# A change to a kernel

A Trainium2 kernel in Tile. Each change is traced through the code before it is run; then its result is given, and at the end why.

## The inputs

From the reference program:

~~~python
D_MODEL = 1024
BATCH = 1
SEQ = 2048
DEPTH = 1
GRID_W = 64
CTX_LEN = 256
N_DIR = 2
CONV_W = 4
EPS = 1e-6
D_MIX = D_MODEL
D_FF = 4 * D_MODEL
GDN_HD = 64
GDN_WIDTH = 3 * D_MODEL // 8
GDN_HEADS = GDN_WIDTH // GDN_HD
GDN_CHUNK = 64
LRU_WIDTH = D_MODEL // 4
LRU_BLOCKS = 4
LRU_BW = LRU_WIDTH // LRU_BLOCKS
LRU_C = 8.0
RWKV_WIDTH = D_MIX - GDN_WIDTH - LRU_WIDTH
RWKV_HD = 64
RWKV_HEADS = RWKV_WIDTH // RWKV_HD
RWKV_DECAY_RANK = 64
RWKV_A_RANK = 64
RWKV_G_RANK = 128
RWKV_GN_EPS = 6.4e-4
RWKV_SIZES = (RWKV_WIDTH, RWKV_WIDTH, RWKV_WIDTH, N_DIR * RWKV_DECAY_RANK, N_DIR * RWKV_A_RANK, RWKV_G_RANK)
RWKV_IN = sum(RWKV_SIZES)
IN_SIZES = (3 * GDN_WIDTH, GDN_WIDTH, N_DIR * GDN_HEADS, N_DIR * GDN_HEADS, LRU_WIDTH, LRU_WIDTH, RWKV_IN)
D_IN = sum(IN_SIZES)
kernel_name = "hybrid_gdn_rglru_rwkv7_prefix_dit"
F32 = jnp.float32
_first_inputs = setup_inputs
_narrow_inputs = setup_inputs
~~~

The reference program's inputs, by name, type and shape:

~~~text
x: float32 [1, 2048, 1024]
c: float32 [1, 1024]
ctx: float32 [1, 256, 1024]
c_ctx: float32 [1024]
ada_w: float32 [1, 1024, 6144]
ada_b: float32 [1, 6144]
norm_mix_pre: float32 [1, 1024]
norm_mix_post: float32 [1, 1024]
norm_ffn_pre: float32 [1, 1024]
norm_ffn_post: float32 [1, 1024]
w_in: float32 [1, 1024, 3608]
gdn_conv: float32 [1, 4, 1152]
gdn_a_log: float32 [1, 2, 6]
gdn_dt_bias: float32 [1, 2, 6]
gdn_norm: float32 [1, 64]
lru_conv: float32 [1, 4, 256]
lru_conv_b: float32 [1, 256]
lru_wa: float32 [1, 2, 4, 64, 64]
lru_ba: float32 [1, 2, 256]
lru_wx: float32 [1, 2, 4, 64, 64]
lru_bx: float32 [1, 2, 256]
lru_lambda: float32 [1, 2, 256]
rwkv_mu: float32 [1, 1536]
rwkv_w0: float32 [1, 2, 384]
rwkv_w_up: float32 [1, 2, 64, 384]
rwkv_a0: float32 [1, 2, 384]
rwkv_a_up: float32 [1, 2, 64, 384]
rwkv_g_up: float32 [1, 128, 384]
rwkv_k_k: float32 [1, 384]
rwkv_k_a: float32 [1, 384]
rwkv_r_k: float32 [1, 6, 64]
rwkv_gn_w: float32 [1, 384]
rwkv_gn_b: float32 [1, 384]
w_out: float32 [1, 1024, 1024]
ffn_up: float32 [1, 1024, 4096]
ffn_down: float32 [1, 4096, 1024]
~~~

## The kernel

This version passes the check below. Parts that the changes do not touch are left out, as marked.

~~~python
from contextlib import ExitStack
from itertools import chain, zip_longest
import concourse.bass as bass
import concourse.tile as tile
from concourse import mybir
F32 = mybir.dt.float32
F32R = mybir.dt.float32r
AF = mybir.ActivationFunctionType
ALU = mybir.AluOpType
PSUM = bass.MemoryType.PSUM
DRAM = bass.MemoryType.DRAM
ADD, SUB, MUL = ALU.add, ALU.subtract, ALU.mult
D = 1024
KD = 8
SEQ = 2048
CTX = 256
T = SEQ + CTX
NP = 9
PW = 260
# ... lines 20 to 27 left out
NCH = T // 64
# ... lines 29 to 58 left out
class K:
    def __init__(self, tc, d, es):
        self.tc, self.nc, self.d = tc, tc.nc, d
        nc = self.nc
        self.V, self.A, self.G, self.PE, self.S = nc.vector, nc.scalar, nc.gpsimd, nc.tensor, nc.sync
        self.const = es.enter_context(tc.tile_pool(name="const", bufs=1))
        self.cols = {}
        self.tables = self.section = None
        self.inside = []
        c = self.const
        self.ident = c.tile([128, 128], F32, name="ident")
        self.G.memset(self.ident, 0.0)
        self.G.affine_select(self.ident, self.ident, pattern=[[-1, 128]], compare_op=ALU.not_equal,
                             fill=1.0, base=0, channel_multiplier=1)
        self.ones2 = c.tile([128, 128], F32, name="ones2")
        self.G.memset(self.ones2, 0.0)
        self.G.memset(self.ones2[0:64, 0:64], 1.0)
        self.G.memset(self.ones2[64:128, 64:128], 1.0)
        self.ones = c.tile([128, 128], F32, name="ones")
        self.G.memset(self.ones, 1.0)
        self.flip = c.tile([128, 128], F32, name="flip")
        self.G.memset(self.flip, 0.0)
        for h in (slice(0, 64), slice(64, 128)):
            self.G.affine_select(self.flip[h, h], self.flip[h, h], pattern=[[1, 64]], compare_op=ALU.not_equal,
                                 fill=1.0, base=-63, channel_multiplier=1)
        self.params()
# ... lines 85 to 90 left out
    def act(self, out, in_, f, scale=1.0, bias=None, acc=None):
        kw = {}
        if bias is not None:
            kw["bias"] = self.col(bias)[0:out.shape[0]] if isinstance(bias, float) else bias
        if acc is not None:
            kw["accum_out"] = acc
        r = self.A.activation(out=out, in_=in_, func=f, scale=scale, **kw)
        if f in TABLED and self.section is not None:
            self.after(r.ins, self.section)
            self.inside.append(r.ins)
        return r
# ... lines 102 to 104 left out
    def table(self, name):
        if name == self.tables:
            return
        r = self.A.preload_act_table_set(name).ins
        for i in self.inside:
            self.after(r, i)
        self.tables, self.section, self.inside = name, r, []
    def tt(self, e, out, a, b, op):
        return e.tensor_tensor(out=out, in0=a, in1=b, op=op)
# ... lines 114 to 117 left out
    def stt(self, out, a, s, b, op0, op1):
        return self.V.scalar_tensor_tensor(out=out, in0=a, scalar=s, in1=b, op0=op0, op1=op1)
    def mm(self, out, l, r, start=True, stop=True):
        self.last = self.PE.matmul(out, l, r, start=start, stop=stop).ins
    def params(self):
        d, S, tc = self.d, self.S, self.tc
# ... lines 124 to 127 left out
        self.pc = {}
        with tc.tile_pool(name="par", bufs=1) as p, tc.tile_pool(name="parp", bufs=2, space=PSUM) as pp:
            for nm, rows in (("A", rowsA), ("B", rowsB)):
                n = sum(r for _, r in rows) + (1 if nm == "B" else 0)
                raw = p.tile([128, 128], F32, name=f"raw{nm}")
# ... lines 133 to 135 left out
                for k, r in rows:
                    src = d[k]
# ... lines 138 to 151 left out
def ada_load(k, wp, j, hf):
    w = wp.tile([128, KD, 512], F32, name="adawt")
    c0 = j * D + hf * 512
    k.S.dma_start(out=w, in_=k.d["ada_w"][0, :, c0:c0 + 512].rearrange("(k p) f -> p k f", p=128))
# ... lines 156 to 158 left out
    for kk in range(1, KD):
# ... lines 160 to 163 left out
def ada_first(k):
# ... lines 165 to 167 left out
    for j, nm in enumerate(("c", "c_ctx")):
        k.act(th[:, j], k.pc[nm], AF.Tanh, scale=0.5)
        k.ts(k.V, th[:, j], th[:, j], 0.5, MUL, 0.5, ADD)
        k.tt(k.V, k.cs[:, j], th[:, j], k.pc[nm], MUL)
    k.sc = c.tile([128, 2, KD], F32, name="sc")
    k.sh = c.tile([128, 2, KD], F32, name="sh")
    with tc.tile_pool(name="adaw", bufs=3) as wp, tc.tile_pool(name="adaa", bufs=2) as p, \
            tc.tile_pool(name="adap", bufs=2, space=PSUM) as pp:
        for j, o in ((1, k.sc), (0, k.sh)):
            a = [p.tile([128, D], F32, name=f"adaacc{i}") for i in range(2)]
            for hf in range(2):
                w = ada_load(k, wp, j, hf)
                f = slice(512 * hf, 512 * hf + 512)
                ada_sum(k, a[0][:, f], w, k.cs[:, 0])
                for kk in range(KD):
                    t = a[1][:, f] if kk == 0 else p.tile([128, 512], F32, name="adat", bufs=3)
                    k.act(t, w[:, kk, :], AF.Copy, scale=k.cs[:, 1, kk:kk + 1])
                    if kk > 0:
                        k.tt(k.G, a[1][:, f], a[1][:, f], t, ADD)
            for i in range(2):
                ps = pp.tile([128, KD], F32, name="adaps")
                ada_col(k, ps, a[i])
                k.tt(k.V, o[:, i], ps, k.pc["ada_b"][:, 8 * j:8 * j + 8], ADD)
    for i in range(2):
        k.stt(k.sc[:, i], k.sc[:, i], 1.0, k.pc["norm_mix_pre"], ADD, MUL)
def ada_rest(k, p, wp, pp):
    d, V = k.d, k.V
    mc = p.tile([128, 2, KD], F32, name="mc")
    for i, (j, gain, dst) in enumerate(((4, None, None), (3, None, None), (2, "norm_mix_post", "gp2"),
# ... lines 197 to 201 left out
        if i < 2:
            ps = pp.tile([128, 512], F32, name="adarps", tag="sm")
            ada_col(k, ps, acc)
            k.tt(V, mc[:, i], ps[:, 0:KD], k.pc["ada_b"][:, 8 * j:8 * j + 8], ADD)
            if i == 0:
                k.stt(mc[:, 0], mc[:, 0], 1.0, k.pc["norm_ffn_pre"], ADD, MUL)
            else:
                k.S.dma_start(out=d["modc"], in_=mc)
        else:
            br = p.tile([128, D], F32, name="br")
            gr = p.tile([128, D], F32, name="gr")
            k.S.dma_start(out=br, in_=d["ada_b"][0:1, j * D:(j + 1) * D].to_broadcast([128, D]))
            k.S.dma_start(out=gr, in_=d[gain][0:1, :].to_broadcast([128, D]))
            for hf in range(2):
                s = slice(512 * hf, 512 * hf + 512)
                ps = pp.tile([128, 512], F32, name="adarps", tag="sm")
                k.mm(ps, k.ones, acc[:, s])
                k.tt(V, br[:, s], ps, br[:, s], ADD)
                k.tt(V, br[:, s], br[:, s], gr[:, s], MUL)
            k.S.dma_start(out=d[dst], in_=br)
class NormT:
    def __init__(self, k, es, tag, bufs=2):
        self.k = k
        tc = k.tc
        self.x = es.enter_context(tc.tile_pool(name=tag + "x", bufs=bufs + 1))
        self.w = es.enter_context(tc.tile_pool(name=tag + "w", bufs=bufs))
        self.ps = es.enter_context(tc.tile_pool(name=tag + "p", bufs=4, space=PSUM))
    def rstd(self, out, ss, n, eps):
        k = self.k
        k.table("natural_log_exp_and_others")
        k.act(out, ss, AF.Ln, scale=1.0 / n, bias=eps)
        k.act(out, out, AF.Exp, scale=-0.5)
    def piece(self, xt, sc, sh):
        k = self.k
        xs = []
        for i in range(2):
# ... lines 238 to 244 left out
            xs.append(x)
        h = self.w.tile([128, KD, 256], F32, name="nh")
        for q in range(4):
            ps = self.ps.tile([128, 2, 256], F32, name="nps")
            for a in range(2):
                for i in range(2):
                    kk = 2 * q + a
                    k.PE.transpose(ps[:, a, 128 * i:128 * i + 128], xs[i][:, 128 * kk:128 * kk + 128], k.ident)
            for a in range(2):
                kk = 2 * q + a
                if a == 0:
                    k.act(h[:, kk, :], ps[:, a, :], AF.Identity, scale=sc[:, kk:kk + 1], bias=sh[:, kk:kk + 1])
                else:
                    k.ts(k.V, h[:, kk, :], ps[:, a, :], sc[:, kk:kk + 1], MUL, sh[:, kk:kk + 1], ADD)
        return h
    def split(self, h):
        k = self.k
        hi = self.w.tile([128, KD, 256], F32R, name="nhi")
        lo = self.w.tile([128, KD, 256], F32R, name="nlo")
        k.V.tensor_copy(hi, h)
        k.tt(k.G, lo, h, hi, SUB)
        return hi, lo
def make_h(k, es):
    d, tc = k.d, k.tc
    if True:
        nt = NormT(k, es, "mh")
        z = es.enter_context(tc.tile_pool(name="mhz", bufs=1))
        zf = z.tile([128, KD, 4], F32, name="zf")
        k.G.memset(zf, 0.0)
        k.S.dma_start(out=d["ht"][:, :, 0:2], in_=zf[:, :, 0:2])
        k.S.dma_start(out=d["ht"][:, :, 258:261], in_=zf[:, :, 0:3])
        k.S.dma_start(out=d["ht"][:, :, 2309:2312], in_=zf[:, :, 0:3])
        for p in (1, 2, 0, 7, 8, 3, 6, 4, 5):
            xt = []
            for i in range(2):
                t = nt.x.tile([128, D], F32, name="mhx")
                src = d["ctx"][0, 128 * i:128 * i + 128, :] if p == 0 else \
                    d["x"][0, 256 * (p - 1) + 128 * i:256 * (p - 1) + 128 * i + 128, :]
                k.S.dma_start(out=t, in_=src)
                xt.append(t)
            j = 1 if p == 0 else 0
            h = nt.piece(xt, k.sc[:, j], k.sh[:, j])
# ... lines 287 to 293 stand in the diff
        self.hp = es.enter_context(tc.tile_pool(name=tag + "h", bufs=hb))
        self.pp = es.enter_context(tc.tile_pool(name=tag + "p", bufs=psb, space=PSUM))
        self.nw = 0
    def weight(self, i, c0, m):
        k = self.k
        raw = self.raw.tile([128, KD, 128], F32, name="wraw", tag="raw")
        k.S.dma_start(out=raw[:, :, 0:m], in_=k.d["w_in"][0, :, c0:c0 + m].rearrange("(k p) f -> p k f", p=128))
        hi = self.w.tile([128, KD, m], F32R, name=f"whi{i}")
        lo = self.w.tile([128, KD, m], F32R, name=f"wlo{i}")
        k.A.copy(hi, raw[:, :, 0:m])
        k.tt(k.V if i % 2 == 0 else k.G, lo, raw[:, :, 0:m], hi, SUB)
# ... lines 305 to 309 left out
    def passes(self, sets):
        self.weights(sets[0])
        ahead = self.load(0)
        for s, cols in enumerate(sets):
            more = sets[s + 1] if s + 1 < len(sets) else ()
            for i in range(len(sets[s - 1]) if s else len(cols), len(cols)):
                self.weight(i, *cols[i])
            for p in range(NP):
                h = ahead
                if p + 1 < NP or more:
                    ahead = self.load((p + 1) % NP)
                self.coming = more if p + 1 == NP else ()
                yield s, p, h
    def load(self, p):
        k = self.k
        out = []
# ... lines 326 to 337 stand in the diff
        ps = self.pp.tile([128, 512], F32, name="proj")
# ... lines 339 to 347 stand in the diff
        if f < len(self.coming):
            self.weight(f, *self.coming[f])
        return ps
    def feat(self, f, h, a=0, b=PW):
        return drain(self.parts(f, h, a, b))
def drain(parts):
    while True:
        try:
            next(parts)
        except StopIteration as e:
            return e.value
def rsq(k, out, ps, scale, eps):
    k.act(out, ps, AF.Ln, scale=scale, bias=eps)
    k.act(out, out, AF.Exp, scale=-0.5)
def to_rows(k, pool, work, dst, src, tags=("rows0", "rows1")):
    n = [work.tile([128, 4, 192], F32, name=f"rows{i}", tag=tags[i], bufs=1) for i in range(2)]
    for c2 in range(2):
        ps = pool.tile([128, 2, 192], F32, name="nps", tag="sm")
        for cc in range(2):
            c = 2 * c2 + cc
            for pr in range(3):
                for par in range(2):
                    h, o = HALF[par], HALF[1 - par]
                    k.mm(ps[o, cc, 64 * pr:64 * pr + 64], src(h, pr, c), k.ident[h, h])
        (k.A.copy if c2 == 0 else k.V.tensor_copy)(n[0][:, 2 * c2:2 * c2 + 2, :], ps)
    for c2 in range(2):
        ps = pool.tile([128, 2, 192], F32, name="nps", tag="sm")
        k.mm(ps, k.flip, n[0][:, 2 * c2:2 * c2 + 2, :])
        (k.V.tensor_copy if c2 == 0 else k.A.copy)(n[1][:, 2 * c2:2 * c2 + 2, :], ps)
    for i in range(2):
        for to in dst(i):
            k.S.dma_start(out=to, in_=n[i])
def gdn_features(k, es):
# ... lines 381 to 392 stand in the diff
        for a, b in ((0, 2), (2, 3)):
            ps = sm.tile([128, 2, 256], F32, name="gssq", tag="sm")
            for j in range(a, b):
                k.mm(ps[:, j - a, :], k.ones2, sq[:, j, :])
            k.act(sq[:, a:b, :], ps[:, 0:b - a, :], AF.Ln, scale=scale, bias=scale * 1e-6)
        k.act(sq, sq, AF.Exp, scale=-0.5)
        k.tt(V, y, y, sq, MUL)
        yr = w.tile([128, 3, 256], F32, name="gyr", bufs=1)
        V.tensor_copy(c4(yr), c4(y)[:, :, :, ::-1])
        for dd, v in enumerate((y, yr)):
            for j in range(3):
                k.S.dma_start(out=d["kq"][dd, :, 4 * p:4 * p + 4, s, j, :],
# ... lines 405 to 409 left out
    before = None
    tiles = lambda c: [(c + 128 * j, 128) for j in range(3)]
    for s, p, h in pj.passes([tiles(GW) + [(C_BA, 24)], tiles(0), tiles(2 * GW)]):
        y = w.tile([128, 3, 256], F32, name="gy")
        f0 = (3, 0, 6)[s]
        for j in range(3):
            ps = yield from pj.parts(j, h)
            k.act(y[:, j, :], ps[:, 0:256], AF.Copy, scale=cw[:, f0 + j:f0 + j + 1])
            for tap in range(1, 4):
                k.stt(y[:, j, :], ps[:, tap:tap + 256], cw[:, 9 * tap + f0 + j:9 * tap + f0 + j + 1], y[:, j, :], MUL, ADD)
            yield
        if s == 0:
            ps = yield from pj.parts(3, h, 2, 258)
# ... lines 423 to 425 left out
        if before:
            yield from normed(*before)
            before = None
        if s == 1 and p > 0:
            next(gt, None)
        k.table("silu_and_others")
        k.act(y, y, AF.Silu)
        if s < 2:
            sq = w.tile([128, 3, 256], F32, name="gsq", bufs=1)
# ... lines 435 to 439 left out
def lru_features(k, es):
    d, tc, V, A, G = k.d, k.tc, k.V, k.A, k.G
    rec = Lru(k, es)
    with ExitStack() as e2:
        pj = Proj(k, e2, "z")
# ... lines 445 to 447 left out
        for s, p, h in pj.passes(sets):
            for i, (c, _) in enumerate(sets[s]):
# ... lines 450 to 452 left out
                ps = yield from pj.parts(i, h, 2, 258)
                if c < C_LX:
                    z = w.tile([128, 256], F32, name="z")
                    k.table("silu_and_others")
# ... lines 457 to 460 left out
                else:
                    k.table("exp_and_others")
                    rec.gate(p, j, ps)
                yield
    with ExitStack() as e2:
        aw = e2.enter_context(tc.tile_pool(name="adarw", bufs=2))
        ap = e2.enter_context(tc.tile_pool(name="adar", bufs=1))
        pp = e2.enter_context(tc.tile_pool(name="lp", bufs=2, space=PSUM))
        yield from ada_rest(k, ap, aw, pp)
    with ExitStack() as e2:
        yield from rec.run(e2)
    yield from rec.finish()
    with ExitStack() as e2:
        yield from rwkv_out(k, e2)
def rwkv_out(k, es):
    d, tc, V, A, G, pc = k.d, k.tc, k.V, k.A, k.G, k.pc
    w = es.enter_context(tc.tile_pool(name="ro", bufs=2))
    pp = es.enter_context(tc.tile_pool(name="rop", bufs=2, space=PSUM))
    k.table("natural_log_exp_and_others")
    for p in range(NP - 1):
        t = slice(256 * p, 256 * p + 256)
        o, o2, bv, rg = [w.tile([128, 3, 256], F32, name=n) for n in ("ro0", "ro1", "robv", "rorg")]
        for x, src in ((o, d["yo"][0]), (o2, d["yo"][1]), (bv, d["bv"]), (rg, d["rg"])):
            k.S.dma_start(out=x, in_=src[:, :, t])
        k.tt(G, o, o, o2, ADD)
        for a, b in ((0, 2), (2, 3)):
            ps = pp.tile([128, 2, 256], F32, name="rops")
            for j in range(a, b):
                k.mm(ps[:, j - a, :], k.ones2, o[:, j, :])
            k.stt(o[:, a:b, :], ps[:, 0:b - a, :], -1.0 / 64, o[:, a:b, :], MUL, ADD)
        yield
        k.act(o2, o, AF.Square)
        for a, b in ((0, 2), (2, 3)):
            ps = pp.tile([128, 2, 256], F32, name="rops")
            for j in range(a, b):
                k.mm(ps[:, j - a, :], k.ones2, o2[:, j, :])
            rsq(k, o2[:, a:b, :], ps[:, 0:b - a, :], 1.0 / 64, 6.4e-4)
        k.tt(V, o2, o2, o, MUL)
        for j in range(3):
            k.ts(V, o2[:, j, :], o2[:, j, :], pc["rwkv_gn_w"][:, j:j + 1], MUL, pc["rwkv_gn_b"][:, j:j + 1], ADD)
        k.tt(G, o2, o2, bv, ADD)
        k.tt(G, o2, o2, rg, MUL)
        k.S.dma_start(out=d["ro"][:, :, t], in_=o2)
        yield
def gates(k, es):
    d, tc, V, A, G = k.d, k.tc, k.V, k.A, k.G
    p = es.enter_context(tc.tile_pool(name="gt", bufs=1))
    def col(name, dd):
        t = p.tile([54, 1], F32, name=f"{name}{dd}")
        k.S.dma_start(out=t, in_=d[name][0, dd, :].rearrange("(h o) -> h o", o=1).unsqueeze(1).to_broadcast([6, 9, 1]))
# ... lines 511 to 516 left out
        k.S.dma_start(out=d["gb"][a, dd].rearrange("h (n t) -> (h n) t", t=256), in_=x)
    msk = p.tile([54, 16, 16], F32, name="msk")
    G.memset(msk, 1.0)
    for dd in range(2):
        b = p.tile([54, 256], F32, name="b", tag=("gsps", "c")[dd])
        k.S.dma_start(out=b, in_=d["ba"][6 * dd:6 * dd + 6, :].rearrange("h (n t) -> (h n) t", t=256))
# ... lines 523 to 526 left out
    for dd in range(2):
# ... lines 528 to 531 left out
        k.S.dma_start(out=x, in_=d["ba"][12 + 6 * dd:18 + 6 * dd, :].rearrange("h (n t) -> (h n) t", t=256))
# ... lines 533 to 553 left out
        pre = p.tile([54, 4, 4], F32, name="pre")
# ... lines 555 to 569 left out
def rwkv_sweep(k, pj):
    d, tc, V, A, G = k.d, k.tc, k.V, k.A, k.G
    pc = k.pc
    with ExitStack() as es:
        c1 = es.enter_context(tc.tile_pool(name="rc", bufs=1))
# ... lines 575 to 596 left out
        for nm in ("rwkv_w_up", "rwkv_a_up", "rwkv_g_up"):
            up = c1.tile([128, RW], F32, name=nm)
            src = d[nm][0]
# ... lines 600 to 610 left out
        ahead = pj.load(order[0])
        for i, p in enumerate(order):
            h = ahead
            if i + 1 < NP:
                ahead = pj.load(order[i + 1])
# ... lines 616 to 636 left out
            kk = w.tile([128, 3, 256], F32, name="kk")
# ... lines 638 to 655 left out
            for dd in range(2):
                pk = w.tile([128, 4, 3, 4, 64], F32, name="pk")
                c = w.tile([128, 3, 256], F32, name="c")
                e3 = w.tile([128, 3, 256], F32, name="e3")
                lw = w.tile([128, 3, 256], F32, name="lw")
# ... lines 661 to 705 left out
def front(k):
    ada_first(k)
    with ExitStack() as es:
        pj = Proj(k, es, "r", psb=3)
# ... lines 710 to 714 left out
    V = k.V
# ... lines 716 to 719 left out
    k.act(e, e, AF.Exp, scale=-1.0)
# ... lines 721 to 731 left out
class Lru:
    def __init__(self, k, es):
        self.k, tc = k, k.tc
        self.w = es.enter_context(tc.tile_pool(name="lw", bufs=1))
        self.x = []
        for j in range(2):
            lx = self.w.tile([128, HPAD], F32, name=f"lx{j}")
            for s in (slice(0, 2), slice(258, 261), slice(2309, 2312)):
                k.G.memset(lx[:, s], 0.0)
            self.x.append(lx)
    def put(self, p, j, ps):
        if p == 0:
            self.k.A.copy(self.x[j][:, 2:258], ps[:, 0:256])
        else:
            self.k.A.copy(self.x[j][:, 261:261 + SEQ].rearrange("p (w r) -> p r w", r=ROWS)[:, 4 * p - 4:4 * p, :],
                          ps[:, 0:256].rearrange("p (r w) -> p r w", w=GRID_W))
    def gate(self, p, j, ps):
# ... lines 749 to 753 left out
        k.act(u, u, AF.Tanh, scale=0.7978845608028654)
        k.stt(u, u, 1.0, ps[:, 0:256], ADD, MUL)
        k.S.dma_start(out=k.d["gg"][:, j, 256 * p - 256:256 * p], in_=u)
    def run(self, es):
        k, w = self.k, self.w
        d, tc, V, A, G, pc = k.d, k.tc, k.V, k.A, k.G, k.pc
        toks = [(0, CTX)] + [(CTX + 512 * i, 512) for i in range(4)]
        c1 = es.enter_context(tc.tile_pool(name="lc", bufs=1))
        pp = es.enter_context(tc.tile_pool(name="lp", bufs=2, space=PSUM))
        wg = c1.tile([128, 2, 2, 2, 128], F32, name="wg")
        G.memset(wg, 0.0)
        for a, nm in ((0, "lru_wa"), (1, "lru_wx")):
            for dd in range(2):
                for b in range(2):
                    s = slice(64 * b, 64 * b + 64)
                    k.S.dma_start(out=wg[s, a, dd, :, s], in_=d[nm][0, dd, b::2].rearrange("n k j -> k n j"))
        sp = c1.tile([128, 4], F32, name="sp")
        k.ts(V, sp, pc["lru_lambda"], -1.0, MUL)
        k.table("exp_and_others")
        softplus(k, c1, sp, 128, 4, "lsp")
        s8 = c1.tile([128, 4], F32, name="s8")
        k.ts(V, s8, sp, 8.0, MUL)
        n8 = c1.tile([128, 4], F32, name="n8")
        k.ts(V, n8, sp, -8.0, MUL)
        cw, cb = pc["lru_conv"], pc["lru_conv_b"]
        xc = None
        def conv(j):
            lx = self.x[j]
            for o, n in toks:
# ... lines 783 to 785 left out
                for tap in range(1, 4):
                    k.stt(y, lx[:, s + tap:s + tap + n], cw[:, 2 * tap + j:2 * tap + j + 1], y, MUL, ADD)
                yield
        def first(j, dd, r, iv, th):
            i4 = 2 * dd + j
            for o, n in toks:
                s = slice(o, o + n)
                k.table("sigmoid_and_others")
                for a, out, b in ((0, r, "lru_ba"), (1, iv, "lru_bx")):
                    ps = pp.tile([128, 512], F32, name="lps")
                    k.mm(ps[:, 0:n], wg[:, a, dd, j, :], xc[:, s])
                    k.act(out[:, s], ps[:, 0:n], AF.Sigmoid, bias=pc[b][:, i4:i4 + 1])
                k.tt(G, iv[:, s], iv[:, s], xc[:, s], MUL)
                yield
            for o, n in toks:
                s = slice(o, o + n)
                k.table("exp_and_others")
                k.act(th[:, s], r[:, s], AF.Tanh, scale=s8[:, i4:i4 + 1])
                k.act(r[:, s], r[:, s], AF.Exp, scale=n8[:, i4:i4 + 1])
                a2 = c1.tile([128, 512], F32, name="la2", bufs=2)[:, 0:n]
                k.tt(G, a2, r[:, s], r[:, s], MUL)
                k.stt(th[:, s], a2, 1.0, th[:, s], ADD, MUL)
                yield
        def second(j, dd, r, iv, th):
            hs = self.x[j][:, 0:SEQ]
            last = 0.0
            for o, n in toks if dd == 0 else toks[:1] + toks[:0:-1]:
                s = slice(o, o + n)
                k.table("sqrt_and_others")
# ... lines 815 to 817 left out
                hh = hs[:, o - CTX:o - CTX + n] if dd == 0 and o > 0 else th[:, s]
                V.tensor_tensor_scan(out=f(hh), data0=f(r[:, s]), data1=f(iv[:, s]), initial=last, op0=MUL, op1=ADD)
                if o > 0 and dd == 1:
                    l = slice(o - CTX, o - CTX + n)
                    k.tt(G, hs[:, l], hs[:, l], hh, ADD)
                t = c1.tile([128, 1], F32, name="lst", bufs=3)
                V.tensor_copy(t, hh[:, 0:1] if dd else hh[:, n - 1:n])
                last = t
                yield
        for j in range(2):
            xc = c1.tile([128, T], F32, name="xc")
            yield from conv(j)
            for dd in range(2):
                t = [c1.tile([128, T], F32, name=nm) for nm in ("lr", "li", "lth")]
                yield from first(j, dd, *t)
                yield from second(j, dd, *t)
    def finish(self):
        k, d = self.k, self.k.d
        for j in range(2):
            hs = self.x[j][:, 0:SEQ]
            for i in range(4):
                l = slice(512 * i, 512 * i + 512)
                gg = self.w.tile([128, 512], F32, name="lgg", bufs=2)
                k.S.dma_start(out=gg, in_=d["gg"][:, j, l])
                gv = gg.rearrange("p (r w) -> p r w", w=GRID_W)
                k.stt(gv, hs.rearrange("p (w r) -> p r w", r=ROWS)[:, 8 * i:8 * i + 8, :], 0.5, gv, MUL, MUL)
                k.S.dma_start(out=d["lo"][:, j, l], in_=gg)
                yield
def piece_of(dd, b):
    return b if dd == 0 or b == 0 else NP - b
def slot_of(dd, i):
    return i if dd == 0 else 3 - i
class Lanes:
    def __init__(self, k, es):
        self.k = k
        self.p = es.enter_context(k.tc.tile_pool(name="ln", bufs=1))
    def invert(self, mu, y, n, psp, upper=False):
        k = self.k
        V, G, A = k.V, k.G, k.A
        q = [slice(32 * i, 32 * i + 32) for i in range(4)]
        fst, snd = (q[0], q[2]), (q[1], q[3])
        c0, c1 = slice(0, 32), slice(32, 64)
        sw = lambda t: t.rearrange("p r c -> p c r")
        ml = self.p.tile([128, 32, 32], F32, name="ml")
# ... lines 862 to 867 stand in the diff
            G.affine_select(yl, ml, pattern=[[-1, 32], [1, 32]], compare_op=ALU.is_ge, fill=0.0, base=-1,
                            channel_multiplier=0)
        V.memset(yl.rearrange("p r c -> p (r c)")[:, 0:1024:33], 1.0)
        tmp = self.p.tile([128, 256], F32, name="ltmp")
        for j in range(1, 31):
            m = 31 - j
            t = tmp[:, 0:j * m].rearrange("p (a i) -> p a i", i=m)
            k.tt(V, t, yl[:, 0:j, j:j + 1].to_broadcast([128, j, m]), ml[:, j:j + 1, j + 1:32].to_broadcast([128, j, m]), MUL)
            s = yl[:, 0:j, j + 1:32]
            k.tt(V, s, s, t, ADD)
            if j % 3 == 0:
                yield
        x = self.p.tile([128, 32, 32], F32, name="x", tag="ml")
        V.transpose(out=x.rearrange("p u i -> p i u"), in_=yl)
        for part, cc in ((slice(0, 128), c1), (fst[0], c0), (fst[1], c0)):
            V.transpose(out=y[part, :, cc].rearrange("p u i -> p i u"), in_=sw(yl[part]))
        for u0 in range(0, n, 16):
            m = min(16, n - u0)
# ... lines 886 to 892 stand in the diff
                A.copy(c[s, 0:m, :], pc[s, 0:m, :])
            py = psp.tile([128, 16, 32], F32, name="lmy", tag="gg")
            for u in range(m):
                for f, s in zip(fst, snd):
                    k.mm(py[f, u, :], c[s, u, :], y[s, u0 + u, c1])
            for f in fst:
# ... lines 899 to 936 stand in the diff
    c1 = es.enter_context(tc.tile_pool(name="gc1", bufs=1))
    colt = c1.tile([128, NCH, 18], F32, name="colt")
    neg = c1.tile([128, 64], F32, name="neg")
    G.memset(neg, 0.0)
    for h in half:
        G.affine_select(neg[h], neg[h], pattern=[[1, 64]], compare_op=ALU.is_ge, fill=-1e30, base=0, channel_multiplier=-1)
    mu = c1.tile([128, 32, 64], F32, name="mu")
    ys = [c1.tile([128, 32, 64], F32, name=f"y{i}") for i in range(2)]
    with tc.tile_pool(name="grow", bufs=1) as rp, tc.tile_pool(name="growp", bufs=2, space=PSUM) as psr:
        rows = rp.tile([64, NCH, 2, 64], F32, name="rows")
        G.memset(rows, 0.0)
        for a in range(3):
            for dd in range(2):
                for par in range(2):
                    o = 32 * (1 - par) + 6 * a + 3 * dd
                    for q in range(2):
                        k.S.dma_start(out=rows[o:o + 3, :, q, :], in_=d["gb"][a, dd, par::2, :].rearrange("h (c t) -> h c t", t=64))
        for c0 in range(0, NCH, 8):
            m = min(8, NCH - c0)
            ps = psr.tile([128, 8, 64], F32, name="gps")
            for c in range(m):
# ... lines 958 to 1037 stand in the diff
        u0 = 12 * dd + 3 * sl
        s, s2 = st[dd], ch.tile([128, 2, 3, 64], F32, name=f"s{dd}")
        st[dd] = s2
        z = psc.tile([128, 3, 64], F32, name="gps")
        for r in range(3):
            for par in range(2):
                h, o = half[par], half[1 - par]
# ... lines 1045 to 1051 stand in the diff
            k.tt(G, se[h], s[h, par], el[h].to_broadcast([64, 3, 64]), MUL)
        yield
        v = psc.tile([128, 3, 64], F32, name="gps")
        for r in range(3):
            for o in half:
                k.mm(v[o, r, :], ys[b % 2][o, u0 + r, :], r_[o, r, :])
        bt = colt[:, c, 12 + 3 * dd:15 + 3 * dd].unsqueeze(2).to_broadcast([128, 3, 64])
        for par in range(2):
            o = half[1 - par]
            k.tt(V, s[o, par], v[o], bt[o], MUL)
        yield
        ds = psc.tile([128, 3, 64], F32, name="gps")
        for r in range(3):
            for par in range(2):
                h, o = half[par], half[1 - par]
                k.mm(ds[h, r, :], kn[o, r, :], s[o, par, r, :])
        for par in range(2):
            h = half[par]
            k.tt(V, s2[h, par], se[h], ds[h], ADD)
        yield
        if p > 0:
            out = psc.tile([128, 3, 64], F32, name="gps")
            for r in range(3):
                for par in range(2):
                    k.mm(out[half[par], r, :], s[:, par, r, :], qa[:, par, r, :])
            os = ch.tile([128, 3, 64], F32, name=f"o{dd}")
            A.copy(os[:, :, ::-1] if dd else os, out)
            t = 64 * (c - 4)
            k.S.dma_start(out=d["go"][dd, :, :, t:t + 64], in_=os)
        yield
    return chains(head, gram, load, lambda b: ln.invert(mu, ys[b % 2], 24, psg), step)
def rwkv_mixer(k, es, ln):
# ... lines 1084 to 1090 stand in the diff
    msk = c1.tile([128, 2, 64], F32, name="msk")
    G.memset(msk, 1.0)
    for eq in range(2):
        for h in half:
            G.affine_select(msk[h, eq, :], msk[h, eq, :], pattern=[[1, 64]], compare_op=ALU.is_ge,
                            fill=0.0, base=eq - 1, channel_multiplier=-1)
    mu = c1.tile([128, 32, 64], F32, name="mu")
    ys = [c1.tile([128, 32, 64], F32, name=f"y{i}") for i in range(2)]
    for t in (mu, *ys):
        G.memset(t, 0.0)
    wend = c1.tile([128, 2, 3, NCH], F32, name="wend")
    k.S.dma_start(out=wend, in_=d["we"].rearrange("d p r c -> p d r c"))
    pre, late = {}, {}
    def head(b):
        pass
    def gram(dd, b, i):
        sl = slot_of(dd, i)
        c = 4 * piece_of(dd, b) + sl
# ... lines 1109 to 1115 stand in the diff
            A.copy(zl[h, par], pk[h, :, 0, :])
            ge = psg.tile([128, 3, 128], F32, name="rg", tag="gg")
            for r in range(3):
                k.mm(ge[:, r, :], pk[h, r, 1:3, :].rearrange("p a t -> p (a t)"), pk[h, r, 0:4:3, :])
            A.copy(mu[h, u:u + 3, :], ge[h, :, 0:64])
            k.tt(V, am[:, par], ge[:, :, 64:128], msk[:, 1:2, :].to_broadcast([128, 3, 64]), MUL)
            k.tt(V, zl[o, par], ge[o, :, 0:64], msk[o, 0:1, :].to_broadcast([64, 3, 64]), MUL)
        pre[dd, b, i] = (am, zl)
    def values(dd, b, i):
        return d["vr"][dd, :, 4 * piece_of(dd, b) + slot_of(dd, i)].rearrange("p a (r x) -> p a r x", x=64)
    st = []
    for dd in range(2):
        s = ch.tile([128, 2, 3, 64], F32, name=f"s{dd}")
        k.S.dma_start(out=s, in_=values(dd, 0, 0))
        for par in range(2):
            G.memset(s[half[par], par], 0.0)
        st.append(s)
    def load(dd, b, i):
        c = 4 * piece_of(dd, b) + slot_of(dd, i)
        uv = ld.tile([128, 2, 3, 64], F32, name="uv", bufs=4)
        k.S.dma_start(out=uv, in_=values(dd, b, i))
        rt = ld.tile([128, 3, 64], F32, name="rt", bufs=4)
        k.S.dma_start(out=rt, in_=d["pk"][dd, :, c, :, 3, :])
        kw = ld.tile([128, 3, 2, 64], F32, name="kw", bufs=2)
        k.S.dma_start(out=kw, in_=d["pk"][dd, :, c, :, 1:3, :])
        kbn = ld.tile([128, 3, 128], F32, name="kbn", bufs=4)
        k.tt(G, kw, kw, wend[:, dd, :, c:c + 1].unsqueeze(3).to_broadcast([128, 3, 2, 64]), MUL)
        tp = psc.tile([128, 3, 128], F32, name="rps")
        for r in range(3):
            k.PE.transpose(tp[:, r, :], kw[:, r].rearrange("p a t -> p (a t)"), k.ident)
        A.copy(kbn, tp)
        late[dd, b, i] = (*pre.pop((dd, b, i)), kbn, uv, rt)
    def step(dd, b, i):
        am, zl, kbn, uv, rt = late.pop((dd, b, i))
        p = piece_of(dd, b)
        sl = slot_of(dd, i)
        c = 4 * p + sl
        u0 = 12 * dd + 3 * sl
        s, s2 = st[dd], ch.tile([128, 2, 3, 64], F32, name=f"s{dd}")
        st[dd] = s2
        if (b, i) < (NP - 1, 3):
            k.S.dma_start(out=s2, in_=values(dd, *divmod(4 * b + i + 1, 4)))
        z = psc.tile([128, 3, 64], F32, name="rps")
        for r in range(3):
            for par in range(2):
                k.mm(z[half[par], r, :], zl[:, par, r, :], s[:, par, r, :])
# ... lines 1162 to 1164 left out
        for par in range(2):
            h = half[par]
            k.tt(G, se[h], s[h, par], wend[h, dd, :, c:c + 1].to_broadcast([64, 3, 64]), MUL)
        yield
        u = psc.tile([128, 3, 64], F32, name="rps")
        for r in range(3):
            for h in half:
                k.mm(u[h, r, :], ys[b % 2][h, u0 + r, :], zz[h, r, :])
        V.tensor_copy(uv[half[0], 0], u[half[0]])
        A.copy(uv[half[1], 1], u[half[1]])
        yield
        ds = psc.tile([128, 3, 64], F32, name="rps")
        for r in range(3):
            for par in range(2):
                h = half[par]
                k.mm(ds[h, r, :], kbn[:, r, h], uv[:, par, r, :])
        for par in range(2):
            h = half[par]
            k.tt(V, s2[h, par], se[h], ds[h], ADD)
        yield
        if p > 0:
            out = psc.tile([128, 3, 64], F32, name="rps")
            for r in range(3):
                for par in range(2):
                    h = half[par]
                    k.mm(out[h, r, :], s[h, par, r, :], rt[h, r, :], True, False)
                    k.mm(out[h, r, :], uv[:, par, r, :], am[:, par, r, :], False, True)
            os = ch.tile([128, 3, 64], F32, name=f"o{dd}")
            A.copy(os[:, :, ::-1] if dd else os, out)
# ... lines 1194 to 1196 left out
    return chains(head, gram, load, lambda b: ln.invert(mu, ys[b % 2], 24, psg, True), step)
def weave(k, main, side, rate, lead):
    owe = 0.0
    while True:
        with k.tc.high_priority(lead):
            if next(main, True):
                break
        owe += rate
        while owe >= 1.0:
            owe -= 1.0
            next(side, None)
    for _ in side:
# ... lines 1209 to 1213 left out
def split_w(k, pool, raw, name, i, shape):
    hi = pool.tile(shape, F32R, name=name + "hi")
    lo = pool.tile(shape, F32R, name=name + "lo")
    k.A.copy(hi, raw)
    k.tt(k.V if i % 2 == 0 else k.G, lo, raw, hi, SUB)
    return hi, lo
PIECES = [3, 4, 2, 5, 1, 6, 0, 7]
def out_proj(k):
    d, tc, V, A, G = k.d, k.tc, k.V, k.A, k.G
    with ExitStack() as es:
        w = es.enter_context(tc.tile_pool(name="ow", bufs=1))
        m = es.enter_context(tc.tile_pool(name="om", bufs=2))
        ps_p = es.enter_context(tc.tile_pool(name="op", bufs=4, space=PSUM))
        nt = NormT(k, es, "on", 1)
        mc = w.tile([128, 2, KD], F32, name="omc")
        k.S.dma_start(out=mc, in_=d["modc"])
        gp = w.tile([128, D], F32, name="ogp")
        k.S.dma_start(out=gp, in_=d["gp2"])
        wo = []
        for kk in range(KD):
            raw = m.tile([128, D], F32, name="oraw")
# ... lines 1235 to 1291 left out
def ffn(k):
    d, tc, V, A, G = k.d, k.tc, k.V, k.A, k.G
    NF = DFF // 128
    with ExitStack() as es:
        c1 = es.enter_context(tc.tile_pool(name="fc", bufs=1))
        gp = c1.tile([128, D], F32, name="fgp")
        k.S.dma_start(out=gp, in_=d["gp5"])
        for hf in range(2):
            pieces = PIECES[4 * hf:4 * hf + 4]
            with ExitStack() as e2:
                acc_p = e2.enter_context(tc.tile_pool(name=f"fa{hf}", bufs=1))
                acc = acc_p.tile([128, 8, D], F32, name="facc")
                with ExitStack() as e3:
                    hp = e3.enter_context(tc.tile_pool(name=f"fh{hf}", bufs=1))
                    uw = e3.enter_context(tc.tile_pool(name=f"fu{hf}", bufs=3))
# ... lines 1307 to 1310 left out
                    hh, hl = [], []
# ... lines 1312 to 1320 left out
                    for f2 in range(NF // 2):
                        acts, downs = [], []
                        for fi in range(2):
                            f = 2 * f2 + fi
                            raw = uw.tile([128, KD, 128], F32, name="uraw", bufs=2)
# ... lines 1326 to 1360 left out
                with tc.tile_pool(name=f"fo{hf}", bufs=3) as fo:
# ... lines 1362 to 1401 left out
~~~

## The check

Each version is built for the chip and then run in the instruction-level simulator with its race detector on. The run must end, and the outputs must be finite and agree with the reference within bounds. A version can fail by a data race, a semaphore race, a deadlock, NaN or inf, wrong values, a read of memory that it has not written, or a refusal by the build. The simulator fills memory that was never written with NaN and refuses most reads of bytes that still belong to an earlier tile. Tile gives a tile its slot at its first write; tiles of one tag take their slots in the order in which the code first writes them, while other ready work may be reordered; a deadlock over slots is found when the kernel is built. The race detector takes semaphore waits and drains, with what follows from them, as order. Queue order serves between TensorE's matmuls and transposes, except in the row-tile case below; on another engine it does not order a compute instruction's write after an earlier compute instruction's read, whatever the distance. It also counts as data races, when nothing orders them, two engines on one PSUM bank and 32-partition quadrant, reads included; two matmuls from different row tiles of one tiling mode into one bank and quadrant; and two Pool instructions in which different Q7 cores both read or both write the same 16 partitions, the cores being counted from each operand's start partition. A wait on an engine's compute instruction covers its earlier compute instructions. Most reads of SBUF or PSUM bytes last written under another tensor's name are refused, padding included.

## Change 1, to the kernel above

~~~diff
--- before.py
+++ after.py
@@ -287,7 +287,7 @@
             o = poff(p) + 2
             k.S.dma_start(out=d["ht"][:, :, o:o + 256], in_=h)
 class Proj:
-    def __init__(self, k, es, tag, psb=2, rawb=2, hb=4):
+    def __init__(self, k, es, tag, psb=2, rawb=2, hb=8):
         self.k, tc = k, k.tc
         self.w = es.enter_context(tc.tile_pool(name=tag + "w", bufs=1))
         self.raw = es.enter_context(tc.tile_pool(name=tag + "r", bufs=rawb))
@@ -326,12 +326,13 @@
         o = poff(p)
         for q in range(2):
             raw = self.raw.tile([128, 4, PW], F32, name="hraw", tag="raw")
-            hh = self.hp.tile([128, 4, PW], F32R, name="hh")
-            hl = self.hp.tile([128, 4, PW], F32R, name="hl")
             k.S.dma_start(out=raw, in_=k.d["ht"][:, 4 * q:4 * q + 4, o:o + PW])
-            k.A.copy(hh, raw)
-            k.tt(k.G, hl, raw, hh, SUB)
-            out.append((hh, hl))
+            for x in (raw[:, 0:2, :], raw[:, 2:4, :]):
+                hh = self.hp.tile([128, 2, PW], F32R, name="hh")
+                hl = self.hp.tile([128, 2, PW], F32R, name="hl")
+                k.A.copy(hh, x)
+                k.tt(k.G, hl, x, hh, SUB)
+                out.append((hh, hl))
         return out
     def parts(self, f, h, a=0, b=PW):
         k = self.k
@@ -339,9 +340,9 @@
         m = self.hi[f].shape[2]
         n = 0
         for kk in range(KD):
-            hh, hl = h[kk // 4]
+            hh, hl = h[kk // 2]
             for w, x in ((self.hi[f], hh), (self.hi[f], hl), (self.lo[f], hh)):
-                k.mm(ps[0:m, 0:b - a], w[:, kk, :], x[:, kk % 4, a:b], n == 0, n == 3 * KD - 1)
+                k.mm(ps[0:m, 0:b - a], w[:, kk, :], x[:, kk % 2, a:b], n == 0, n == 3 * KD - 1)
                 n += 1
             if kk % 3 == 2:
                 yield
@@ -381,12 +382,13 @@
     d, tc, V, A, G = k.d, k.tc, k.V, k.A, k.G
     cw = k.pc["gdn_conv"]
     c4 = lambda v: v.rearrange("p r (n t) -> p r n t", t=64)
-    pj = Proj(k, es, "g")
+    pj = Proj(k, es, "g", hb=6)
     w = es.enter_context(tc.tile_pool(name="gfw", bufs=2))
     sm = es.enter_context(tc.tile_pool(name="gss", bufs=2, space=PSUM))
     gt = gates(k, es)
     def rows(p, y, dst):
-        to_rows(k, sm, w, lambda i: [d[dst][i, :, 4 * p:4 * p + 4, :]], lambda h, pr, c: y[h, pr, 64 * c:64 * c + 64])
+        to_rows(k, sm, w, lambda i: [d[dst][i, :, 4 * p:4 * p + 4, :]], lambda h, pr, c: y[h, pr, 64 * c:64 * c + 64],
+                ("gsq", "gyr"))
     def normed(p, y, sq, s):
         scale = 64.0 if s else 1.0
         k.table("natural_log_exp_and_others")
@@ -862,6 +864,9 @@
         yl = self.p.tile([128, 32, 32], F32, name="yl")
         for part, cc in ((slice(0, 128), c0), (snd[0], c1), (snd[1], c1)):
             V.transpose(out=sw(ml[part]), in_=mu[part, :, cc].rearrange("p u i -> p i u"))
+        mo = self.p.tile([128, 24, 32], F32, name="mo")
+        for f in fst:
+            A.copy(mo[f, 0:n, :], mu[f, 0:n, c1])
         if not upper:
             A.copy(yl, ml)
         else:
@@ -886,7 +891,7 @@
             pc = psp.tile([128, 16, 32], F32, name="lmc", tag="gg")
             for u in range(m):
                 for f, s in zip(fst, snd):
-                    k.mm(pc[s, u, :], mu[f, u0 + u, c1], x[f, u0 + u, :])
+                    k.mm(pc[s, u, :], mo[f, u0 + u, :], x[f, u0 + u, :])
             yield
             c = self.p.tile([128, 16, 32], F32, name="lc")
             for s in snd:
@@ -899,38 +904,37 @@
                 A.copy(y[f, u0:u0 + m, c1], py[f, 0:m, :])
             yield
 def chains(head, gram, load, lanes, step):
-    def ready(b):
-        for i in range(4):
-            for dd in range(2):
-                gram(dd, b, i)
-                yield
-        yield from lanes(b)
-    head(0)
-    yield from ready(0)
+    def grams(b):
+        if b < NP:
+            head(b)
+            for i in range(4):
+                for dd in range(2):
+                    gram(dd, b, i)
+                    yield
+    def inverses(b):
+        if b < NP:
+            yield from lanes(b)
+    yield from grams(0)
+    yield from inverses(0)
+    yield from grams(1)
     for dd in range(2):
         load(dd, 0, 0)
     for b in range(NP):
-        more = b + 1 < NP
-        if more:
-            head(b + 1)
-        ahead = ready(b + 1) if more else iter(())
+        inv, ahead = inverses(b + 1), grams(b + 2)
         for i in range(4):
             both = [step(dd, b, i) for dd in range(2)]
             for n, _ in enumerate(both[0]):
                 next(both[1])
                 yield
-                if n == 1:
+                if n == 1 and (b, i) < (NP - 1, 3):
                     for dd in range(2):
-                        if i < 3:
-                            load(dd, b, i + 1)
-                for _ in range(1 if i < 2 else 2):
-                    if next(ahead, True) is None:
-                        yield
-        for _ in ahead:
+                        load(dd, *divmod(4 * b + i + 1, 4))
+                if next(inv, True) is None:
+                    yield
+                if n % 2 == 1 and next(ahead, True) is None:
+                    yield
+        for _ in inv:
             yield
-        if more:
-            for dd in range(2):
-                load(dd, b + 1, 0)
 def gdn_mixer(k, es, ln):
     d, tc, V, A, G = k.d, k.tc, k.V, k.A, k.G
     half = HALF
@@ -958,80 +962,88 @@
                 k.PE.transpose(ps[:, c, :], rows[:, c0 + c].rearrange("p a t -> p (a t)"), k.ident[0:64, 0:64])
             for par in range(2):
                 V.tensor_copy(colt[half[par], c0:c0 + m, :], ps[half[par], 0:m, 32 * par:32 * par + 18])
-    ld = es.enter_context(tc.tile_pool(name="gld", bufs=13))
+    ld = es.enter_context(tc.tile_pool(name="gld", bufs=2))
     w = es.enter_context(tc.tile_pool(name="gmw", bufs=2))
     ch = es.enter_context(tc.tile_pool(name="gch", bufs=2))
-    psg = es.enter_context(tc.tile_pool(name="gpg", bufs=1, space=PSUM))
+    psg = es.enter_context(tc.tile_pool(name="gpg", bufs=2, space=PSUM))
     psc = es.enter_context(tc.tile_pool(name="gpc", bufs=2, space=PSUM))
-    kzs = [c1.tile([128, 3, 2, 64], F32, name=f"kz{i}") for i in range(3)]
+    kzs = [c1.tile([128, 3, 2, 64], F32, name=f"kz{i}") for i in range(4)]
     for t in (mu, *ys, *kzs):
         G.memset(t, 0.0)
     v4 = lambda x: x.rearrange("p r (c i) -> p r c i", i=64)
-    hd, pre, late = {}, {}, {}
+    hd, ee, late = {}, {}, {}
+    def spread(dd, b, i0, n, dst, o):
+        c = 4 * piece_of(dd, b) + i0
+        for par in range(2):
+            src = d["gb"][0, dd, par::2, 64 * c:64 * c + 64 * n].unsqueeze(0).to_broadcast([64, 3, 64 * n])
+            k.S.dma_start(out=dst[half[1 - par if o else par]], in_=src)
+    def decays():
+        if k.tables not in ("exp_and_others", "natural_log_exp_and_others"):
+            k.table("exp_and_others")
     def head(b):
         for dd in range(2):
-            p = piece_of(dd, b)
-            c0 = 4 * p
-            e = w.tile([128, 3, 256], F32, name="e", bufs=4)
-            dm = w.tile([128, 3, 256], F32, name="dm")
-            t = slice(256 * p, 256 * p + 256)
-            for par in range(2):
-                src = d["gb"][0, dd, par::2, t].unsqueeze(0).to_broadcast([64, 3, 256])
-                k.S.dma_start(out=e[half[par]], in_=src)
-                k.S.dma_start(out=dm[half[1 - par]], in_=src)
+            c0 = 4 * piece_of(dd, b)
+            dm = w.tile([128, 3, 256], F32, name="dm", bufs=6)
+            spread(dd, b, 0, 4, dm, True)
             col = colt[:, c0:c0 + 4, 3 * dd:3 * dd + 3].rearrange("p c r -> p r c").unsqueeze(3).to_broadcast([128, 3, 4, 64])
             k.tt(G, v4(dm), v4(dm), col, SUB)
             k.tt(G, v4(dm), v4(dm), neg.unsqueeze(1).unsqueeze(1).to_broadcast([128, 3, 4, 64]), ADD)
-            if k.tables not in ("exp_and_others", "natural_log_exp_and_others"):
-                k.table("exp_and_others")
-            k.act(e, e, AF.Exp)
+            decays()
             k.act(dm, dm, AF.Exp)
-            hd[dd, b] = (e, dm)
+            hd[dd, b] = dm
     def gram(dd, b, i):
-        dm = hd[dd, b][1]
         sl = slot_of(dd, i)
         c = 4 * piece_of(dd, b) + sl
-        cc = slice(64 * sl, 64 * sl + 64)
-        kz = kzs[(8 * b + 2 * i + dd) % 3]
-        kq = ld.tile([128, 2, 3, 64], F32, name="kq", bufs=2)
-        qa = ld.tile([128, 2, 3, 64], F32, name="qa")
-        d2 = ld.tile([128, 3, 64], F32, name="d2", bufs=2)
+        kz = kzs[(8 * b + 2 * i + dd) % 2]
+        kq = ld.tile([128, 3, 64], F32, name="kq")
+        d2 = ld.tile([128, 3, 64], F32, name="d2")
         for par in range(2):
             k.S.dma_start(out=kz[half[par], :, 1 - par, :], in_=d["kq"][dd, half[par], c, 0])
-        k.S.dma_start(out=kq, in_=d["kq"][dd, :, c])
-        k.tt(G, d2, dm[:, :, cc], colt[:, c, 12 + 3 * dd:15 + 3 * dd].unsqueeze(2).to_broadcast([128, 3, 64]), MUL)
-        ps = psg.tile([128, 3, 128], F32, name="gg")
+        k.S.dma_start(out=kq, in_=d["kq"][dd, :, c, 0])
+        k.tt(G, d2, hd[dd, b][:, :, 64 * sl:64 * sl + 64], colt[:, c, 12 + 3 * dd:15 + 3 * dd].unsqueeze(2).to_broadcast([128, 3, 64]), MUL)
+        ps = psg.tile([128, 3, 64], F32, name="gg")
         for r in range(3):
-            k.mm(ps[:, r, :], kz[:, r], kq[:, :, r, :])
+            k.mm(ps[:, r, :], kz[:, r], kq[:, r, :])
         u = 12 * dd + 3 * sl
-        for par in range(2):
-            o = half[1 - par]
-            k.tt(V, qa[o, par], ps[o, :, 64:128], dm[o, :, cc], MUL)
-        k.stt(mu[:, u:u + 3, :], ps[:, :, 0:64], -1.0, d2, MUL, MUL)
-        pre[dd, b, i] = qa
+        k.stt(mu[:, u:u + 3, :], ps, -1.0, d2, MUL, MUL)
     def load(dd, b, i):
         sl = slot_of(dd, i)
         c = 4 * piece_of(dd, b) + sl
-        qa = pre.pop((dd, b, i))
-        e = hd[dd, b][0][:, :, 64 * sl:64 * sl + 64]
+        if i == 0:
+            e = w.tile([128, 3, 256], F32, name="e", bufs=4)
+            spread(dd, b, 0, 4, e, False)
+            decays()
+            k.act(e, e, AF.Exp)
+            ee[dd] = e
+        e = ee[dd][:, :, 64 * sl:64 * sl + 64]
+        kz = kzs[2 + (8 * b + 2 * i + dd) % 2]
         kq = ld.tile([128, 2, 3, 64], F32, name="kqe", bufs=4)
+        qa = ld.tile([128, 2, 3, 64], F32, name="qa", bufs=4)
         vn = ld.tile([128, 3, 64], F32, name="vn", bufs=4)
         kn = ld.tile([128, 3, 64], F32, name="kn", bufs=4)
         k.S.dma_start(out=kq, in_=d["kq"][dd, :, c])
         k.S.dma_start(out=kn, in_=d["kg"][dd, :, c, :].rearrange("p (r x) -> p r x", x=64))
         k.S.dma_start(out=vn, in_=d["vg"][dd, :, c, :].rearrange("p (r x) -> p r x", x=64))
+        ps = psg.tile([128, 3, 64], F32, name="gg")
+        for par in range(2):
+            A.copy(kz[half[par], :, 1 - par, :], kq[half[par], 0])
+        for r in range(3):
+            k.mm(ps[:, r, :], kz[:, r], kq[:, 1, r, :])
+        for par in range(2):
+            h, o = half[par], half[1 - par]
+            k.tt(V, qa[o, par], ps[o], hd[dd, b][o, :, 64 * sl:64 * sl + 64], MUL)
+            k.tt(G, qa[h, par], kq[h, 1], e[h], MUL)
         k.tt(G, kq[:, 0], kq[:, 0], e, MUL)
-        for par in range(2):
-            k.tt(G, qa[half[par], par], kq[half[par], 1], e[half[par]], MUL)
-        k.tt(G, kn, kn, colt[:, c, 6 + 3 * dd:9 + 3 * dd].unsqueeze(2).to_broadcast([128, 3, 64]), MUL)
-        late[dd, b, i] = (kq, qa, vn, kn)
+        for r in range(3):
+            k.act(kn[:, r, :], kn[:, r, :], AF.Copy, scale=colt[:, c, 6 + 3 * dd + r:7 + 3 * dd + r])
+        late[dd, b, i] = (kq, qa, vn, kn, e[:, :, 63:64])
     st = []
     for dd in range(2):
         s = ch.tile([128, 2, 3, 64], F32, name=f"s{dd}")
         G.memset(s, 0.0)
         st.append(s)
     def step(dd, b, i):
-        kq, qa, vn, kn = late.pop((dd, b, i))
+        kq, qa, vn, kn, el = late.pop((dd, b, i))
         p = piece_of(dd, b)
         sl = slot_of(dd, i)
         c = 4 * p + sl
@@ -1045,7 +1057,6 @@
                 k.mm(z[o, r, :], kq[h, 0, r, :], s[h, par, r, :])
         r_ = ch.tile([128, 3, 64], F32, name=f"r{dd}", bufs=1)
         k.tt(V, r_, vn, z, SUB)
-        el = v4(hd[dd, b][0])[:, :, sl, 63:64]
         se = ch.tile([128, 3, 64], F32, name=f"se{dd}", bufs=1)
         for par in range(2):
             h = half[par]
@@ -1084,7 +1095,7 @@
     d, tc, V, A, G = k.d, k.tc, k.V, k.A, k.G
     half = HALF
     c1 = es.enter_context(tc.tile_pool(name="rc1", bufs=1))
-    ld = es.enter_context(tc.tile_pool(name="rld", bufs=12))
+    ld = es.enter_context(tc.tile_pool(name="rld", bufs=16))
     ch = es.enter_context(tc.tile_pool(name="rch", bufs=2))
     psg = es.enter_context(tc.tile_pool(name="rpg", bufs=2, space=PSUM))
     psc = es.enter_context(tc.tile_pool(name="rpc", bufs=2, space=PSUM))
@@ -1109,7 +1120,7 @@
         u = 12 * dd + 3 * sl
         am = ld.tile([128, 2, 3, 64], F32, name="am")
         zl = ld.tile([128, 2, 3, 64], F32, name="zl")
-        pk = ld.tile([128, 3, 4, 64], F32, name="pk", bufs=3)
+        pk = ld.tile([128, 3, 4, 64], F32, name="pk", bufs=2)
         k.S.dma_start(out=pk, in_=d["pk"][dd, :, c])
         for par in range(2):
             h, o = half[par], half[1 - par]
~~~

### Trace

1. The hunks, in order.
- `Proj.__init__`: default `hb` 4 to 8.
- `Proj.load`: `hh`, `hl` become `[128, 2, PW]`, four pairs per load.
- `parts`: indices `kk // 2`, `kk % 2`.
- `gdn_features`: `hb=6`; `to_rows` takes tags `gsq`, `gyr`.
- `invert`: new tile `mo`, a ScalarE copy of `mu[f, 0:n, c1]`.
- `invert`: the `pc` matmul reads `mo` in place of `mu`.
- `chains`: grams run two blocks ahead; the final drain covers `inv` only.
- `gdn_mixer`: `gld` 13 to 2, `gpg` 1 to 2, four `kzs`, `dm` bufs 6; `e` and the q half of the gram move into `load`.
- GDN `step`: `el` comes from `late`.
- `rwkv_mixer`: `rld` 12 to 16; `pk` bufs 3 to 2.

2. Projection. For `kk = 5`, `h[2]` is `raw[:, 0:2]` of `q = 1`, which is ht rows 4 and 5, and `kk % 2 = 1` selects row 5. For `kk = 7`, `h[3]` at index 1 is row 7. The indices agree. With `hb=6`, one piece holds four slots and `ahead` gets two; its other two wait for readers of the current piece. Those readers are matmuls, followed by `k.act` evacuations that Tile may order ahead of the waiting copies. The earlier value 4 on half as many tiles equals 8 now, so 6 is tighter, but no cycle follows from the printed lines: the current piece's work needs no later `hh` write.

3. Tags `gsq` and `gyr`. Both have `bufs=1` and are sized to the larger tile: 4·192·4 = 3072 bytes against 3·256·4 = 3072. `n[0]` waits for the earlier `sq` to be released. Which `sq` is still pending when `rows` is called depends on left-out lines 405 to 409 and 435 to 439.

4. `mo`. It is written for `f` in `fst`, rows `0:24`, and read as `mo[f, u0 + u, :]` with `u0 + u` at most 23. Every byte read is written first.

5. Yield counts. `step` yields four times: after `se`, after the `v`/`u` phase, after `ds`, and at the end (outside `if p > 0` in the GDN text; the RWKV tail is left out). So `n` runs 0 to 3, with 16 values per block. `next(inv)` is called 16 times and `next(ahead)` 8 times per block. `grams` has 8 yields, with `head` before the first, so all eight grams are issued without a drain. Call k lands at `i = k // 2`, giving gram `(dd = k % 2, i)`.

6. Does a gram of block b+2 overwrite `mu` before inverse b+1 has read it? The first `next(inv)` comes at `i = 0, n = 0`. It issues the transposes into `ml` and the `mo` copies, up to the yield at `j = 3`. The first gram comes at `n = 1`. After hunk 6 no later printed line of `invert` reads `mu`. Tile tracks the write after read, so this closes. Before the loop, `inverses(0)` finishes before `grams(1)`.

7. `ys`. Inverse b+1 writes `ys[(b+1) % 2]` while steps of b read `ys[b % 2]`. `invert` has 10 yields in the `j` loop and 2 + 2 after it, 14 in all, so it ends within the 16 calls. Step (b+1, 0) follows in program order.

8. Tag `gg` across yields. `pc` is written, a yield follows, and then `c` reads it. Calls 1 to 10 of `inv` end in the `j` loop. Call 11 (`i = 2, n = 2`) writes the first `pc`, and call 12 (`n = 3`) reads it before that trip's gram. Call 12 also writes and copies `py`. Call 13 (`i = 3, n = 0`) writes the second `pc`. At `n = 1`, GDN `load` runs for both `dd` and takes two `gg` tiles before call 14 reads `pc`. With two slots, `pc` holds one. Load 0's `ps` takes the other, and its readers, the `qa` products, need nothing from `pc`. Load 1's `ps` takes the slot freed by load 0, or waits for the copies of `pc`. Those copies need a slot for `c`, whose earlier tile was released by matmuls issued before. No cycle forms. Two live tiles never share a bank.

9. RWKV `am` and `zl` slots. They are written in `gram` and released after `step`. Before the loop, blocks 0 and 1 write 16 tiles of each tag, as many as there are slots. The first gram of block 2 comes at `i = 0, n = 1` and needs step (0, 0, 0) to release. `zl` is read in phase 0, already issued. `am` is read in phase 3, under `if p > 0`, issued later in the code. For b = 0, p = 0 and `am` has no reader, so it frees after its write. For b = 1, gram (0, 3, 0) needs the `am` slot of (0, 1, 0), which step phase 3 reads.

10. Can that phase 3 depend on the blocked gram? The blocked write `k.tt(V, am[:, par], ge...)` holds `ge`, a `gg` slot, and `par = 1` takes the second. Phases 2 and 3 use `rps` from `psc`, `kbn`, `uv`, `rt` and `ys[1]`, all produced earlier. `rps` tiles are written in code order, and the loads' `tp` tiles at `n = 1` need only `kw` and free slots. None of them needs `gg` or the gram. Since other ready work may be reordered, phase 3 runs and frees the slot. At `n = 3`, gram (1, 3, 0) follows phase 3 of both directions. Each later trip repeats this pattern, so the 16 slots suffice with no margin.

11. GDN `dm`, six slots. Blocks 0 and 1 hold four. `head(b+2)` runs at `i = 0` of block b, and `dm` of b is still read by loads up to (b, 3). Blocks b, b+1 and b+2 make six. Block b−1 was last read in load (b−1, 3), issued earlier. This fits.

12. `e`, four slots. Load (b+1, 0) at `i = 3, n = 1` takes two, after the last read of the two of block b in phase 0 of step (b, 3). `el` is sliced at load time, so the new `ee[dd]` does not change step (b, 3). `e[:, :, 63:64]` of the 64-wide slice is the old `v4(...)[:, :, sl, 63:64]`.

13. GDN `load` values. `kz` parity is `dd`, so gram uses tiles 0 and 1 and load uses 2 and 3, all zeroed, with only the `1 - par` blocks rewritten. `A.copy` keeps each partition range. The copy reads `kq[half, 0]` before `kq[:, 0]` is scaled by `e`, and Tile orders that write after the read. The matmul gives the old columns 64:128. `qa` has all four quarters written. The pointer scale is an fp32 `[128, 1]` slice. `qa`, `kq`, `vn` and `kn` have four slots for two current and two next tiles. The last load is (8, 3), and the guard stops `divmod(36, 4)`.

14. Space. PSUM grows by one bank for `gpg`; the banks held at the same time depend on left-out lines 1209 to 1213. In SBUF, `mo` adds 3072 bytes, `dm` 12288, `kz` 1536 and RWKV `am`/`zl` 12288. GDN `qa` frees 13824, `kq` 1536, GDN `hh`/`hl` 8320, RWKV `pk` 3072, and the two `rows` tags 6144. The total cannot be formed from the printed lines.

15. No fault is certain from the printed lines. The riskiest new access is the gram of block b+2 writing `mu` during inverse b+1; it is closed by the `mo` copy issued at the first `next(inv)`. Slot deadlock on `am`, `hh` or the shared `gsq` tag, and a space refusal, remain possible through unseen lines. The forecast is a pass.

Verdict before the run: it passes the check (chance of passing: 62 in 100).

### Result

The version passed the check.

## Why change 1 passed

A near version deadlocked:

~~~text
DeadlockException: Deadlock detected!
Tile dm_18842 (needed by I-18843, InstDMACopy from kernel.py::979) is waiting for a slot of tag 'dm' (without tag= or offset=, a tile's tag is its name) of pool 'gmw' (bufs=4); all of that tag's slots are held by dm_17818, dm_17825, dm_18427, dm_18433.
Tile e_20940 (needed by I-20941, InstDMACopy from kernel.py::979) is waiting for a slot of tag 'e' (without tag= or offset=, a tile's tag is its name) of pool 'gmw' (bufs=4); all of that tag's slots are held by e_18621, e_18646, e_19659, e_19684.
[cut]
~~~

From that version to this one:

~~~diff
--- before.py
+++ after.py
@@ -984,5 +984,5 @@
         for dd in range(2):
             c0 = 4 * piece_of(dd, b)
-            dm = w.tile([128, 3, 256], F32, name="dm", bufs=4)
+            dm = w.tile([128, 3, 256], F32, name="dm", bufs=6)
             spread(dd, b, 0, 4, dm, True)
             col = colt[:, c0:c0 + 4, 3 * dd:3 * dd + 3].rearrange("p c r -> p r c").unsqueeze(3).to_broadcast([128, 3, 4, 64])
~~~

The place that the near version tests is the slot count of `dm`. `chains` now runs `grams(b + 2)` during block b, so `head(b + 2)` writes two `dm` tiles at `i = 0, n = 1`. The `qa` product has moved into `load`, so `hd[dd, b]` is read until load (b, 3), issued at `i = 2`. Three blocks of two directions make six live tiles, and `bufs=6` provides them.

With `bufs=4` the message shows `dm_18842` waiting on four holders, likely blocks 0 and 1, with the waiter the first tile of block 2. The message is cut, so the cycle is inferred from the code. The two grams of block 2 at `i = 0` likely take both `gg` slots, and their reader `k.stt(mu[:, u:u + 3, :], ps, -1.0, d2, MUL, MUL)` needs `d2`, hence the new `dm`. Load (0, 2) needs a later `gg` tile before block 0's `dm` can be released. The wait of `e_20940` likely follows from that stall.

The deciding rule is Tile's allocation rule, partly stated in the message: a tile waits for a free slot of its tag, and tiles of one tag are first written in code order. Five slots: not run.

On a chip. No chip run of this version is shown, and a pass in the simulator leaves that open.

The trace in hindsight. Step 11 decided it: blocks b, b+1 and b+2 make six `dm` tiles against six slots. It did not trace the `gg` cycle that a smaller count closes, and step 15 ranked `mu` as riskiest instead.

Step 10 is false in one item: "Phases 2 and 3 use ... `ys[1]`"; `ys[b % 2]` is read in phase 1, the `u` matmuls. Its conclusion stands.

Steps 3, 5 (the RWKV yield count) and 14 rested on left-out lines. The pass settles the doubts on space and on slot deadlock for `am`, `hh` and `gsq`. "No margin" at 16 slots is not run.

To carry over. When a change starts a producer a block earlier or moves a tile's last reader later, count that tag's tiles live from first write to last read in code order and compare with `bufs`. Check also whether work blocked on that slot holds another tag's slot that the last reader needs.
